# A change to a kernel

A Trainium2 kernel in raw Bass for eight cores. Each change is traced through the code before it is run; then its result is given, and at the end why.

## The inputs

From the reference program:

~~~python
D_MODEL = 2048
BATCH = 8
SEQ = 2048
DEPTH = 1
HEAD_DIM = 64
N_Q_HEADS = D_MODEL // HEAD_DIM
N_KV_HEADS = 4
GQA_GROUP = N_Q_HEADS // N_KV_HEADS
WINDOW = 128
GLA_HEADS = 4
GLA_DK = (D_MODEL // 2) // GLA_HEADS
GLA_DV = D_MODEL // GLA_HEADS
GLA_GATE_RANK = 16
GLA_GATE_NORMALIZER = 16.0
GLA_CHUNK = 64
FFN_HIDDEN = ((8 * D_MODEL // 3 + 255) // 256) * 256
RMS_EPS = 1e-6
MASK_VALUE = -1e30
IN_WIDTHS = (
    N_Q_HEADS * HEAD_DIM,
    N_KV_HEADS * HEAD_DIM,
    N_KV_HEADS * HEAD_DIM,
    GLA_HEADS * GLA_DK,
    GLA_HEADS * GLA_DK,
    GLA_HEADS * GLA_DV,
    GLA_GATE_RANK,
    GLA_HEADS * GLA_DV,
    D_MODEL,
    D_MODEL,
)
D_IN = sum(IN_WIDTHS)
kernel_name = "hybrid_swa_sink_gla_swiglu_block"
def setup_inputs(seed: int = 0) -> dict:
    key = jax.random.key(seed)
    ks = jax.random.split(key, 14)
    f32 = jnp.float32
    def normal(k, shape, scale):
        return jax.random.normal(k, shape, f32) * scale
    return {
        "x": jax.random.normal(ks[0], (BATCH, SEQ, D_MODEL), f32),
        "norm1_w": 1.0 + normal(ks[1], (DEPTH, D_MODEL), 0.02),
        "w_in": normal(ks[2], (DEPTH, D_MODEL, D_IN), D_MODEL ** -0.5),
        "gla_gate_w2": normal(ks[3], (DEPTH, GLA_GATE_RANK, GLA_HEADS * GLA_DK), GLA_GATE_RANK ** -0.5),
        "gla_gate_b": normal(ks[4], (DEPTH, GLA_HEADS * GLA_DK), 0.02),
        "attn_sinks": normal(ks[5], (DEPTH, N_Q_HEADS), 0.5),
        "gla_norm_w": 1.0 + normal(ks[6], (DEPTH, GLA_DV), 0.02),
        "w_out": normal(ks[7], (DEPTH, D_MODEL, D_MODEL), D_MODEL ** -0.5),
        "norm2_w": 1.0 + normal(ks[8], (DEPTH, D_MODEL), 0.02),
        "w_ffn_gate": normal(ks[9], (DEPTH, D_MODEL, FFN_HIDDEN), D_MODEL ** -0.5),
        "w_ffn_up": normal(ks[10], (DEPTH, D_MODEL, FFN_HIDDEN), D_MODEL ** -0.5),
        "w_ffn_down": normal(ks[11], (DEPTH, FFN_HIDDEN, D_MODEL), FFN_HIDDEN ** -0.5),
        "final_norm_w": 1.0 + normal(ks[12], (D_MODEL,), 0.02),
    }
~~~

## The kernel

This version passes the check below. Parts that the changes do not touch are left out, as marked.

~~~python
import numpy as np
import concourse.bass as bass
import concourse.mybir as mybir
from collections import deque
from concourse.bass_utils import run_bass_kernel_spmd
F32 = mybir.dt.float32
BF16 = mybir.dt.bfloat16
AF = mybir.ActivationFunctionType
ALU = mybir.AluOpType
D = 2048
T = 2048
HT = 1024
NTL = HT // 128
KC = D // 128
FF = 5632
HC = FF // 128
# ... lines 17 to 19 left out
EPS = 1e-6
NEG = -30000.0
KB = 1024
CELL = 256
RING = 4
PIECES = (15, 15, 14)
# ... lines 26 to 28 left out
class Sched:
# ... lines 30 to 36 left out
    def op(self, eng, fn, reads=(), writes=(), dma=False, chan=None):
        o = Op()
        o.eng = eng
        o.fn = fn
        o.is_dma = dma
        o.inc = 16 if dma else 1
        o.chan = ("dma", chan) if dma else eng
        o.signal = bool(dma)
        o.count = None
        best = {}
        def add(d):
            if (not d.is_dma) and (not dma) and d.eng == eng and eng == "pe":
                return
            b = best.get(d.chan)
            if b is None or d.seq > b.seq:
                best[d.chan] = d
        for r in reads:
            w = self.last_w.get(r)
            if w is not None:
                add(w)
            if isinstance(r, tuple) and r[0] == "ps":
                for rd in self.readers.get(r, {}).values():
                    if rd.eng != eng:
                        add(rd)
        for r in writes:
            w = self.last_w.get(r)
            if w is not None:
                add(w)
            for rd in self.readers.get(r, {}).values():
                add(rd)
        o.deps = list(best.values())
        lst = self.chan_ops.setdefault(o.chan, [])
        o.seq = len(lst)
        lst.append(o)
        wset = set(writes)
        for r in wset:
            self.last_w[r] = o
            self.readers[r] = {}
        for r in reads:
            if r not in wset:
                self.readers.setdefault(r, {})[o.chan] = o
        self.streams[eng].append(o)
        return o
    def finalize_on(self, eng, ops):
        self.final_waits.append((eng, list(ops)))
    def emit(self):
# ... lines 83 to 92 left out
        for chan, ops in self.chan_ops.items():
# ... lines 94 to 100 left out
            if any_sig:
                sems[chan] = nc.alloc_semaphore(name="sm%d" % nsem)
# ... lines 103 to 107 left out
        with nc.Block() as block:
            for e in ENGS:
# ... lines 110 to 113 left out
                def body(engine, stream=stream, fin=fin):
                    known = {}
                    for o in stream:
                        for d in o.deps:
                            if known.get(d.chan, 0) >= d.count:
                                continue
                            engine.wait_ge(sems[d.chan], d.count)
                            known[d.chan] = d.count
                        ins = o.fn(engine)
                        if o.signal:
                            ins.then_inc(sems[o.chan], o.inc)
                    for d in fin:
                        if known.get(d.chan, 0) >= d.count:
                            continue
                        engine.wait_ge(sems[d.chan], d.count)
# ... lines 129 to 134 left out
        self.off = off
# ... lines 136 to 151 left out
    def k(self, r0=0, r1=None, c0=0, c1=None):
        r1 = self.rows if r1 is None else r1
        c1 = self.w if c1 is None else c1
        out = []
        for r in range(r0, r1):
            b0 = self.off + (r * self.w + c0) * self.es
            b1 = self.off + (r * self.w + c1) * self.es
            out.extend(range(b0 // CELL, (b1 + CELL - 1) // CELL))
        return out
    def f(self, c0, c1):
        b0 = self.off + c0 * self.es
        b1 = self.off + c1 * self.es
        return list(range(b0 // CELL, (b1 + CELL - 1) // CELL))
# ... lines 165 to 167 left out
def build_nc():
    nc = bass.Bass("TRN2", target_bir_lowering=False)
    S = Sched(nc)
    def din(name, shape):
        return nc.dram_tensor(name, list(shape), F32, kind="ExternalInput").ap()
# ... lines 173 to 185 left out
    mk = din("mk", [128, 2, 512])
# ... lines 187 to 198 left out
    def alloc(name, shape, dt, at=None):
        seen[name] = seen.get(name, 0) + 1
        nm = "%s%d" % (name, seen[name])
        if at is None:
            at = cur[0]
            b = Buf(nc, nm, base, at, shape, dt)
            cur[0] = (b.end + CELL - 1) // CELL * CELL
        else:
            b = Buf(nc, nm, base, at, shape, dt)
        assert b.end <= TOTAL, (shape, at, b.end)
        return b
# ... lines 210 to 220 left out
    wsl = [alloc("wsl", [KC, 512], BF16) for _ in range(RING)]
    X = alloc("X", [KC, HT], BF16)
    mT = alloc("mT", [KC, HT], BF16)
    M0 = cur[0]
    MSZ = TOTAL - M0
    assert MSZ >= 76 * KB, MSZ
    ffT = alloc("ffT", [HC, HT], BF16, at=mT.off)
    yX = alloc("yX", [4, D], F32, at=X.off)
    W0 = M0 + 56 * KB
# ... lines 230 to 233 left out
    a_pT = [[alloc("a_pT", [512], BF16, at=c + (12 + b * 4 + j) * KB) for j in range(4)] for b in range(2)]
    a_q = [alloc("a_q", [4, 512], BF16, at=M0 + 40 * KB), alloc("a_q", [4, 512], BF16, at=c + 20 * KB)]
    a_sg = [alloc("a_sg", [4, 512], BF16, at=M0 + 44 * KB), alloc("a_sg", [4, 512], BF16, at=c + 24 * KB)]
    a_tmp = [alloc("a_tmp", [512], F32, at=c + (28 + 2 * j) * KB) for j in range(2)]
    a_t1 = alloc("a_t1", [512], F32, at=c + 32 * KB)
    a_t2 = alloc("a_t2", [512], F32, at=c + 34 * KB)
    maskb = alloc("maskb", [2, 512], BF16, at=c + 36 * KB)
    Sst = [alloc("Sst", [2, 512], F32, at=c + 4 * KB * j) for j in range(2)]
    Sbf = [alloc("Sbf", [2, 512], BF16, at=c + 8 * KB + 2 * KB * j) for j in range(2)]
    g_v = [alloc("g_v", [512], BF16, at=c + (12 + j) * KB) for j in range(4)]
    g_rs = [alloc("g_rs", [512], BF16, at=c + (16 + j) * KB) for j in range(4)]
    g_tmp = [alloc("g_tmp", [512], F32, at=c + (20 + 2 * j) * KB) for j in range(2)]
    g_S2 = [alloc("g_S2", [512], F32, at=c + (24 + 2 * j) * KB) for j in range(2)]
    g_G = [alloc("g_G", [512], BF16, at=c + (28 + j) * KB) for j in range(2)]
    g_ktok = [alloc("g_ktok", [256], BF16, at=c + 30 * KB + 512 * j) for j in range(2)]
    g_attm = [alloc("g_attm", [128], BF16, at=c + 31 * KB + 256 * j) for j in range(2)]
    g_sc = [alloc("g_sc", [3, 2, 8], F32, at=M0 + 75 * KB + 512 + 256 * j) for j in range(2)]
    qd = alloc("qd", [2, HT], BF16, at=M0 + 40 * KB)
    ki = alloc("ki", [2, HT], BF16, at=M0 + 44 * KB)
    eg = alloc("eg", [2, 512], F32, at=M0 + 48 * KB)
    ei = alloc("ei", [2, 512], F32, at=M0 + 52 * KB)
    gm_ = alloc("gm_", [2, 512], F32, at=M0 + 56 * KB)
    gl_ = alloc("gl_", [2, 512], F32, at=M0 + 60 * KB)
    w2b = alloc("w2b", [1024], F32, at=M0 + 64 * KB)
    glrT = alloc("glrT", [HT], F32, at=M0 + 68 * KB)
    gnws = alloc("gnws", [512], F32, at=M0 + 72 * KB)
    scanm = alloc("scanm", [512], BF16, at=M0 + 74 * KB)
    tril = alloc("tril", [128], F32, at=M0 + 75 * KB)
# ... lines 262 to 267 stand in the diff
    xn0 = [alloc("xn0", [D], BF16, at=M0 + 4 * KB * j) for j in range(9)]
    ps = [nc.alloc_psum_tensor("ps%d" % i, [128, 512], F32) for i in range(8)]
    pools = {"m": [0, 1, 2], "s": [3, 4, 5, 6, 7]}
    pix = {"m": 0, "s": 0}
    def bank(p):
        lst = pools[p]
        b = lst[pix[p] % len(lst)]
        pix[p] += 1
        return b
    def trview(b):
        return ps[b][:, 0:256].bitcast(BF16).rearrange("p (a b) -> p a b", a=4)
    stc = [0]
    def scol():
        j = stc[0] % 128
        stc[0] += 1
        return stat.ap[:, j:j + 1], [("st", j)]
    wlist = []
    WQ = {"issued": 0, "used": 0}
    def wkeys(slot, part, nparts):
        return [("w", slot, q) for q in range(4) if q % nparts == part]
    def issue_load():
        i = WQ["issued"]
        if i >= len(wlist):
            return
        slot = i % RING
        parts = wlist[i]
        for p, (dst_fn, src) in enumerate(parts):
            S.op("pool", (lambda e, dst_fn=dst_fn, src=src, slot=slot: e.dma_start(out=dst_fn(wsl[slot].ap), in_=src)),
                 writes=wkeys(slot, p, len(parts)), dma=True, chan=("w", slot, p))
        WQ["issued"] = i + 1
    def take():
        i = WQ["used"]
        WQ["used"] = i + 1
        return i % RING
    def full(w_, src, c0, n=512):
        return [((lambda d, n=n: d[:, :, 0:n]), src[:, :, c0:c0 + n])]
    def wres(slot):
        return [("w", slot, q) for q in range(4)]
    def mm(mms, reads, writes):
        def fn(e):
            ins = None
            for (o_, l_, r_, s0, s1) in mms:
                ins = e.matmul(o_, lhsT=l_, rhs=r_, start=s0, stop=s1)
            return ins
        return S.op("pe", fn, reads=reads, writes=writes)
    def act(out_ap, in_ap, func, reads, writes, **kw):
        S.op("act", lambda e: e.activation(out=out_ap, in_=in_ap, func=func, **kw), reads=reads, writes=writes)
    def tt(eng, out_ap, a, b, op, reads, writes):
        S.op(eng, lambda e: e.tensor_tensor(out=out_ap, in0=a, in1=b, op=op), reads=reads, writes=writes)
    def stt(out_ap, a, sc, b, op0, op1, reads, writes):
        S.op("dve", lambda e: e.scalar_tensor_tensor(out=out_ap, in0=a, scalar=sc, in1=b, op0=op0, op1=op1),
             reads=reads, writes=writes)
    def ts(eng, out_ap, a, s1, s2, op0, op1, reads, writes):
        if s2 is None:
            S.op(eng, lambda e: e.tensor_scalar(out=out_ap, in0=a, scalar1=s1, scalar2=None, op0=op0), reads=reads,
                 writes=writes)
        else:
            S.op(eng, lambda e: e.tensor_scalar(out=out_ap, in0=a, scalar1=s1, scalar2=s2, op0=op0, op1=op1),
                 reads=reads, writes=writes)
    def copy(eng, out_ap, in_ap, reads, writes):
        if eng == "act":
            S.op("act", lambda e: e.copy(out=out_ap, in_=in_ap), reads=reads, writes=writes)
        else:
            S.op(eng, lambda e: e.tensor_copy(out=out_ap, in_=in_ap), reads=reads, writes=writes)
    def memset(eng, ap, v, writes):
# ... lines 333 to 341 stand in the diff
    chain_q = deque()
    side_q = deque()
    def step(q):
        while q:
            try:
                next(q[0])
# ... lines 348 to 356 stand in the diff
                pass
    cst_tmp = alloc("cst_tmp", [2, 128], F32, at=W0)
    S.op("sp", lambda e: e.dma_start(out=nw.ap[:, 0, :], in_=n1), writes=["nw"], dma=True, chan="c0")
    S.op("sp", lambda e: e.dma_start(out=cst_tmp.ap, in_=cst), writes=cst_tmp.all, dma=True, chan="c2")
    S.op("sp", lambda e: e.dma_start(out=nw.ap[:, 1, :], in_=n2), writes=["nw2"], dma=True, chan="c1")
    S.op("sp", lambda e: e.dma_start(out=sinkexp.ap, in_=sink_l), writes=["sinkexp"], dma=True, chan="c3")
    copy("dve", identb.ap, cst_tmp.ap[:, 0, :], cst_tmp.all, ["identb"])
    memset("dve", pconst.ap[:, 0:1], -0.5, ["pconst"])
    memset("dve", onesb.ap, 1.0, ["onesb"])
    for half in range(2):
        wlist.append(full(0, w_in_v, O_AK))
        for kvh in range(4):
            wlist.append(full(0, w_in_v, O_AQ + kvh * 512))
            wlist.append(full(0, w_in_v, O_GA + kvh * 512))
        for h in range(4):
            wlist.append([((lambda d: d[:, :, 0:256]), w_in_v[:, :, O_GQ + h * 256:O_GQ + (h + 1) * 256]),
                          ((lambda d: d[:, :, 256:512]), w_in_v[:, :, O_GK + h * 256:O_GK + (h + 1) * 256])])
            wlist.append(full(0, w_in_v, O_GV + h * 512))
            wlist.append(full(0, w_in_v, O_GR + h * 512))
            wlist.append(full(0, w_in_v, O_GB + h * 512))
        for g in range(4):
            wlist.append(full(0, w_out_v, g * 512))
        for j in range(HC // 2):
            wlist.append([((lambda d: d[:, :, 0:256]), w_g_v[:, :, j * 256:(j + 1) * 256]),
                          ((lambda d: d[:, :, 256:512]), w_u_v[:, :, j * 256:(j + 1) * 256])])
        for g in range(4):
            k0 = 0
            for np_ in PIECES:
                wlist.append([((lambda d, np_=np_: d[:, 0:np_, :]), w_d_v[:, k0:k0 + np_, g * 512:(g + 1) * 512])])
                k0 += np_
# ... lines 387 to 394 stand in the diff
                ins = None
                for j in range(4):
                    k = q * 4 + j
                    ins = e.transpose(out=tv[:, j, :], in_=src[:, k * 128:(k + 1) * 128], identity=identb.ap)
                return ins
            S.op("pe", tr, reads=src_k + ["identb"], writes=[("ps", b)])
            sc = nw.ap[:, nwi, q * 4:(q + 1) * 4].unsqueeze(2).to_broadcast([128, 4, 128])
            tt("dve", X.ap[:, q * 4:(q + 1) * 4, t * 128:(t + 1) * 128], tv, sc, ALU.mult,
               [("ps", b), "nw", "nw2"], X.k(q * 4, q * 4 + 4, t * 128, (t + 1) * 128))
    def norm1_load(half, t, buf):
        r0 = half * HT + t * 128
        S.op("pool", lambda e: e.dma_start(out=buf.ap, in_=x[r0:r0 + 128, :]), writes=buf.all, dma=True,
             chan=("xn", buf.off))
    def norm1_tile(half, t, buf):
        ss, ssk = scol()
        S.op("act", lambda e: e.activation(out=X.ap[:, :, t * 128:(t + 1) * 128],
                                           in_=buf.ap.rearrange("p (a b) -> p a b", a=KC), func=AF.Square,
                                           accum_out=ss), reads=buf.all, writes=xk(t) + ssk)
        r, rk = rstd_pool(ss, ssk, D)
        yield
        ts("dve", buf.ap, buf.ap, r, None, ALU.mult, None, buf.all + rk, buf.all)
        yield
        transposes(buf.ap, buf.all, t, 0)
        yield
    def grp_feat(slot, c0, m, tb, evac):
        b = bank("m")
        mm([(ps[b][0:m, :], wsl[slot].ap[:, k, c0:c0 + m], X.ap[:, k, tb * 512:(tb + 1) * 512], k == 0, k == KC - 1)
# ... lines 422 to 452 left out
    def proj_unit(u, slots):
        kvh, tb = u
        st_ = (kvh * 2 + tb) % 2
# ... lines 456 to 480 left out
    def att_unit(half, u):
        kvh, tb = u
        st_ = (kvh * 2 + tb) % 2
# ... lines 484 to 486 left out
        def front(n):
            kbs = kbs_of(n)
            buf = n % 2
            items = []
            for half_ in range(2):
                hs = slice(half_ * 64, half_ * 64 + 64)
# ... lines 493 to 503 left out
        def back(n):
            kbs = kbs_of(n)
            buf = n % 2
# ... lines 507 to 532 left out
    def gates_pre(h, tb):
        for dk in range(2):
# ... lines 535 to 541 left out
        act(gl_.flat, gl_.flat, AF.Exp, gl_.all, gl_.all, scale=-1.0)
        act(gl_.flat, gl_.flat, AF.Ln, gl_.all, gl_.all, bias=1.0)
        yield
        tt("dve", gm_.flat, gm_.flat, gl_.flat, ALU.subtract, gm_.all + gl_.all, gm_.all)
        for dk in range(2):
            S.op("dve", lambda e, dk=dk: e.tensor_tensor_scan(out=gl_.ap[:, dk, :], data0=scanm.ap,
                                                              data1=gm_.ap[:, dk, :], initial=0.0, op0=ALU.mult,
                                                              op1=ALU.add),
                 reads=scanm.all + gm_.k(dk, dk + 1), writes=gl_.k(dk, dk + 1))
# ... lines 551 to 555 left out
    def gates_fin(h, tb):
        sc = g_sc[h % 2]
        act(eg.flat, gm_.flat, AF.Exp, gm_.all, eg.all, scale=1.0 / 16)
        act(ei.flat, gm_.flat, AF.Exp, gm_.all, ei.all, scale=-1.0 / 16)
        for j, (src, col) in enumerate(((gl_, 127), (gm_, 127), (gl_, 63))):
            v = src.flat.rearrange("p (a b c) -> p a b c", a=2, b=4)[:, :, :, col]
            act(sc.ap[:, j, :, tb * 4:(tb + 1) * 4], v, AF.Exp, src.all, [("gsc", h % 2, j, tb)], scale=1.0 / 16)
    def gates_side(h):
        for _ in gates_pre(h, 0):
            yield
        gates_fin(h, 0)
        yield
        for _ in gates_pre(h, 1):
            yield
    def s_init(half, h):
        st_ = Sst[h % 2]
        if half == 0:
            memset("pool", st_.flat, 0.0, st_.all)
        else:
            spdma(st_.flat, sd[h], [("sd", h)], st_.all, ("sl", h % 2))
    def chain_pair(half, h, t0):
        st_, sb_ = Sst[h % 2], Sbf[h % 2]
        sc = g_sc[h % 2]
        def c1(t):
            tb = t // 4
            cs = slice(t * 128, (t + 1) * 128)
            qk = qd.k(0, 2, t * 128, (t + 1) * 128)
            kk = ki.k(0, 2, t * 128, (t + 1) * 128)
            if half * NTL + t > 0:
# ... lines 585 to 590 stand in the diff
            am = g_attm[t % 2]
            tt("dve", am.ap, ps[b][:, 0:128], tril.ap, ALU.mult, [("ps", b)] + tril.all, am.all)
            b2 = bank("s")
            tv = trview(b2)
            def tr(e):
                ins = None
                for dk in range(2):
                    ins = e.transpose(out=tv[:, dk, :], in_=ki.ap[:, dk, cs], identity=identb.ap)
                return ins
            S.op("pe", tr, reads=kk + ["identb"], writes=[("ps", b2)])
            kt = g_ktok[t % 2]
            copy("act", kt.ap, tv[:, 0:2, :].rearrange("p a b -> p (a b)"), [("ps", b2)], kt.all)
        def c2(t):
# ... lines 604 to 606 left out
            bo = bank("s")
            first = half * NTL + t == 0
            l = [(ps[bo][:, :], am.ap, v.ap, True, first)]
            rd = am.all + v.all
            if not first:
                for dk in range(2):
                    l.append((ps[bo][:, :], qd.ap[:, dk, cs], sb_.ap[:, dk, :], False, dk == 1))
                rd = rd + qd.k(0, 2, t * 128, (t + 1) * 128) + sb_.all
            mm(l, rd, [("ps", bo)])
            G = g_G[t % 2]
# ... lines 617 to 631 stand in the diff
            stt(G.ap, ps[bo][:, :], r, rs.ap, ALU.mult, ALU.mult, [("ps", bo)] + rk + rs.all, G.all)
        def c3(t):
            G = g_G[t % 2]
            b = bank("s")
            tv = trview(b)
            def tr(e):
                ins = None
                for j in range(4):
                    ins = e.transpose(out=tv[:, j, :], in_=G.ap[:, j * 128:(j + 1) * 128], identity=identb.ap)
                return ins
            S.op("pe", tr, reads=G.all + ["identb"], writes=[("ps", b)])
            mk_ = mT.k(h * 4, h * 4 + 4, t * 128, (t + 1) * 128)
            mv = mT.ap[:, h * 4:(h + 1) * 4, t * 128:(t + 1) * 128]
            tt("dve", mv, tv, mv, ALU.add, [("ps", b)] + mk_, mk_)
        a, b_ = t0, t0 + 1
        c1(a)
        yield
        c2(a)
        yield
# ... lines 651 to 658 stand in the diff
            spdma(sd[h], st_.flat, st_.all, [("sd", h)], ("ss", h % 2))
        yield
    def gla_head(half, h):
        slot = take()
        for tb in range(2):
            for dk in range(2):
                def evq(b, dk=dk, tb=tb):
                    stt(qd.ap[:, dk, tb * 512:(tb + 1) * 512], ps[b][:, :], 1.0 / 16, eg.ap[:, dk, :], ALU.mult,
                        ALU.mult, [("ps", b)] + eg.k(dk, dk + 1), qd.k(dk, dk + 1, tb * 512, (tb + 1) * 512))
                grp_feat(slot, dk * 128, 128, tb, evq)
                tick()
            for dk in range(2):
                def evk(b, dk=dk, tb=tb):
                    tt("dve", ki.ap[:, dk, tb * 512:(tb + 1) * 512], ps[b][:, :], ei.ap[:, dk, :], ALU.mult,
                       [("ps", b)] + ei.k(dk, dk + 1), ki.k(dk, dk + 1, tb * 512, (tb + 1) * 512))
                grp_feat(slot, 256 + dk * 128, 128, tb, evk)
                if tb == 1 and dk == 1:
                    issue_load()
                tick()
            if tb == 0:
                gates_fin(h, 1)
        drain(chain_q)
        if h == 0 and half == 0:
            copy("pool", kprev.ap, kT.ap[:, :, HT - 128:HT], kT.k(0, 4, HT - 128, HT), kprev.all)
            copy("pool", vprev.ap, vT.ap[:, NTL - 1, :].rearrange("p (a b) -> p a b", a=4), vT.k(NTL - 1, NTL),
# ... lines 684 to 688 left out
        for p in range(4):
            if p > 0:
                chain_q.append(chain_pair(half, h, 2 * p - 2))
            for t in (2 * p, 2 * p + 1):
                def evv(b, t=t):
                    copy("act", g_v[t % 4].ap, ps[b][:, :], [("ps", b)], g_v[t % 4].all)
                grp_tok(sv, 0, 512, t, evv)
                if t == NTL - 1:
                    issue_load()
                tick()
            for t in (2 * p, 2 * p + 1):
                def evr(b, t=t):
# ... lines 701 to 703 left out
                    stt(rs.ap, tmp.ap, 1.0, ps[b][:, :], ALU.add, ALU.mult, tmp.all + [("ps", b)], rs.all)
                grp_tok(sr, 0, 512, t, evr)
                if t == NTL - 1:
                    issue_load()
                tick()
            for t in (2 * p, 2 * p + 1):
                def evb(b, t=t):
                    tmp = g_tmp[t % 2]
                    rs = g_rs[t % 4]
                    act(tmp.ap, ps[b][:, :], AF.Tanh, [("ps", b)], tmp.all, scale=0.5)
                    stt(rs.ap, tmp.ap, 1.0, rs.ap, ALU.add, ALU.mult, tmp.all + rs.all, rs.all)
                    tt("pool", rs.ap, rs.ap, gnws.ap, ALU.mult, rs.all + gnws.all, rs.all)
                grp_tok(sb2, 0, 512, t, evb)
                if t == NTL - 1:
                    issue_load()
                tick()
# ... lines 720 to 730 stand in the diff
    def norm2_tile(t):
        s_, sk_ = scol()
        S.op("dve", lambda e: e.tensor_reduce(out=s_, in_=ssb.ap[:, t * 4:t * 4 + 4], axis=mybir.AxisListType.X,
                                              op=ALU.add),
             reads=[("ss", t, g) for g in range(4)], writes=sk_)
# ... lines 736 to 742 stand in the diff
        slots = {}
        def xload(i):
# ... lines 745 to 813 stand in the diff
        S.op("dve", lambda e: e.tensor_reduce(out=s_, in_=ssb.ap[:, 32 + t * 4:32 + t * 4 + 4],
# ... lines 815 to 850 stand in the diff
        hs = hsl[j]
        keep = half == 1 and t >= 4
        if keep:
            dst = yX.ap[:, t - 4, g * 512:(g + 1) * 512]
            dk_ = yX.k(t - 4, t - 3, g * 512, (g + 1) * 512)
        else:
            dst, dk_ = hs.ap, hs.all
        tt("dve", dst, ps[b][:, :], hs.ap, ALU.add, [("ps", b)] + hs.all, dk_)
        jk = silu[t % 3]
# ... lines 860 to 935 stand in the diff
         writes=wres(0), dma=True, chan=("w", 0, 0))
    WQ["issued"] = 1
    S.op("pool", lambda e: e.dma_start(out=glrw.ap, in_=w_in_v[:, :, O_GLR:O_GLR + 16]), writes=["glrw"], dma=True,
         chan="glrw")
    for t in range(4, 8):
        norm1_load(0, t, xn0[t])
    for _ in range(3):
        issue_load()
    for t in range(4):
        for _ in norm1_tile(0, t, xn0[t]):
            pass
    for half in range(2):
        if half == 0:
            def n1b():
                for t in range(4, 8):
# ... lines 951 to 961 stand in the diff
        if half == 0:
            act(sinkexp.ap, sinkexp.ap, AF.Exp, ["sinkexp"], ["sinkexp"])
# ... lines 964 to 971 stand in the diff
            slots = (take(), take())
            for tb in range(2):
                proj_unit((kvh, tb), slots)
                drain(chain_q)
                chain_q.append(att_unit(half, (kvh, tb)))
            if kvh == 2:
                side_q.append(gates_side(0))
        drain(side_q)
        for h in range(4):
            gla_head(half, h)
        wout_stage(half)
        ffn_gu(half)
        drain(side_q)
        down_stage(half)
    S.finalize_on("sp", out_dmas)
    S.emit()
    return nc
def _consts():
# ... lines 990 to 994 left out
    mk = np.zeros((128, 2, 512), np.float32)
    mprev = np.where(j > i, 0.0, NEG).astype(np.float32)
    mcur = np.where(j <= i, 0.0, NEG).astype(np.float32)
    mk[:, 0, :] = np.tile(mprev, (1, 4))
    mk[:, 1, :] = np.tile(mcur, (1, 4))
# ... lines 1000 to 1002 left out
def make_in_maps(inputs, ncores=8):
    f = lambda a: np.ascontiguousarray(np.asarray(a, dtype=np.float32))
    x = f(inputs["x"])
    cst, mk = _consts()
# ... lines 1007 to 1038 left out
~~~

## The check

Each version is built for the chip and then run in the instruction-level simulator with its race detector on. The run must end, and the outputs must be finite and agree with the reference within bounds. A version can fail by a data race, a semaphore race, a deadlock, NaN or inf, wrong values, a read of memory that it has not written, or a refusal by the build. The simulator fills memory that was never written with NaN and refuses most reads of bytes that still belong to an earlier tile.

## Change 1, to the kernel above

~~~diff
--- before.py
+++ after.py
@@ -262,6 +262,7 @@
     hboff = [48, 52, 32, 36, 40, 44, 24, 28]
     hb = [alloc("hb", [D], BF16, at=M0 + o_ * KB) for o_ in hboff]
     hsl = [alloc("hsl", [512], F32, at=W0 + 3 * KB + 2 * KB * j) for j in range(4)]
+    hw = [alloc("hw", [512], F32, at=W0 + 3 * KB + 2 * KB * j) for j in range(8)]
     silu = [alloc("silu", [512], BF16, at=W0 + KB * j) for j in range(3)]
     xnr = [alloc("xnr", [D], BF16, at=W0 + 11 * KB + 4 * KB * j) for j in range(2)]
     fnw_sb = alloc("fnw_sb", [D], F32, at=W0 + 11 * KB)
@@ -333,9 +334,9 @@
         S.op(eng, lambda e: e.memset(ap, v), writes=writes)
     def spdma(out_ap, in_ap, reads, writes, chan):
         return S.op("sp", lambda e: e.dma_start(out=out_ap, in_=in_ap), reads=reads, writes=writes, dma=True, chan=chan)
-    def rstd_pool(ss_ap, ss_k, n):
+    def rstd_pool(ss_ap, ss_k, n, f=1.0):
         t_ap, t_k = scol()
-        ts("pool", t_ap, ss_ap, 1.0 / n, EPS, ALU.mult, ALU.add, ss_k, t_k)
+        ts("pool", t_ap, ss_ap, f / n, f * EPS, ALU.mult, ALU.add, ss_k, t_k)
         r_ap, r_k = scol()
         tt("pool", r_ap, t_ap, pconst.ap[:, 0:1], ALU.pow, t_k + ["pconst"], r_k)
         return r_ap, r_k
@@ -348,9 +349,25 @@
                 return
             except StopIteration:
                 q.popleft()
+    par = []
     def tick():
         step(chain_q)
         step(side_q)
+        for gen in list(par):
+            try:
+                next(gen)
+            except StopIteration:
+                par.remove(gen)
+    def drain_par():
+        while par:
+            for gen in list(par):
+                try:
+                    next(gen)
+                except StopIteration:
+                    par.remove(gen)
+    def sleep(n):
+        for _ in range(n):
+            yield
     def drain(q):
         while q:
             for _ in q.popleft():
@@ -387,8 +404,8 @@
     def xk(t):
         return X.k(0, KC, t * 128, (t + 1) * 128)
     XTB = [sum([xk(t) for t in range(tb * 4, tb * 4 + 4)], []) for tb in range(2)]
-    def transposes(src, src_k, t, nwi, gap=False):
-        for q in range(4):
+    def transposes(src, src_k, t, nwi, qs=(0, 1, 2, 3)):
+        for q in qs:
             b = bank("s")
             tv = trview(b)
             def tr(e, q=q, tv=tv):
@@ -585,6 +602,10 @@
                 for dk in range(2):
                     act(sb_.ap[:, dk, :], st_.ap[:, dk, :], AF.Copy, st_.k(dk, dk + 1) + [("gsc", h % 2, 2, tb)],
                         sb_.k(dk, dk + 1), scale=sc.ap[:, 2, dk, t:t + 1])
+            for dk in range(2):
+                s2 = g_S2[dk]
+                ts("pool", s2.ap, st_.ap[:, dk, :], sc.ap[:, 0, dk, t:t + 1], None, ALU.mult, None,
+                   st_.k(dk, dk + 1) + [("gsc", h % 2, 0, tb)], s2.all)
             b = bank("s")
             mm([(ps[b][:, 0:128], ki.ap[:, dk, cs], qd.ap[:, dk, cs], dk == 0, dk == 1) for dk in range(2)], qk + kk,
                [("ps", b)])
@@ -617,15 +638,13 @@
             ss, ssk = scol()
             S.op("act", lambda e: e.activation(out=G.ap, in_=ps[bo][:, :], func=AF.Square, accum_out=ss),
                  reads=[("ps", bo)], writes=G.all + ssk)
-            r, rk = rstd_pool(ss, ssk, 512)
+            r, rk = rstd_pool(ss, ssk, 512, 16.0)
             bus = []
             for dk in range(2):
                 bu = bank("s")
                 bus.append(bu)
                 mm([(ps[bu][:, :], kt.ap[:, dk * 128:(dk + 1) * 128], v.ap, True, True)], kt.all + v.all, [("ps", bu)])
                 s2 = g_S2[dk]
-                ts("pool", s2.ap, st_.ap[:, dk, :], sc.ap[:, 0, dk, t:t + 1], None, ALU.mult, None,
-                   st_.k(dk, dk + 1) + [("gsc", h % 2, 0, tb)], s2.all)
                 stt(st_.ap[:, dk, :], ps[bu][:, :], sc.ap[:, 1, dk, t:t + 1], s2.ap, ALU.mult, ALU.add,
                     [("ps", bu), ("gsc", h % 2, 1, tb)] + s2.all, st_.k(dk, dk + 1))
             rs = g_rs[t % 4]
@@ -651,8 +670,8 @@
         c1(b_)
         yield
         c2(b_)
+        yield
         c3(a)
-        yield
         yield
         c3(b_)
         if t0 == NTL - 2 and half == 0:
@@ -720,11 +739,6 @@
             drain(chain_q)
         drain(side_q)
         chain_q.append(chain_pair(half, h, NTL - 2))
-    RS = {"i": 0}
-    def rslot():
-        j = RS["i"] % 4
-        RS["i"] += 1
-        return j
     def hview(half, t, g):
         r0 = half * HT + t * 128
         return hd[r0:r0 + 128, g * 512:(g + 1) * 512]
@@ -736,7 +750,10 @@
         r, rk = rstd_pool(s_, sk_, D)
         yield
         ts("dve", hb[t].ap, hb[t].ap, r, None, ALU.mult, None, hb[t].all + rk, hb[t].all)
-        transposes(hb[t].ap, hb[t].all, t, 1)
+        yield
+        transposes(hb[t].ap, hb[t].all, t, 1, (0, 1))
+        yield
+        transposes(hb[t].ap, hb[t].all, t, 1, (2, 3))
         yield
     def wout_stage(half):
         seq = [(g, t) for g in range(4) for t in range(NTL)]
@@ -745,69 +762,75 @@
             if i >= len(seq):
                 return
             g, t = seq[i]
-            j = rslot()
-            slots[i] = j
             r0 = half * HT + t * 128
-            spdma(hsl[j].ap, x[r0:r0 + 128, g * 512:(g + 1) * 512], [], hsl[j].all, ("hl", j))
-        for i in range(3):
+            spdma(hw[i % 8].ap, x[r0:r0 + 128, g * 512:(g + 1) * 512], [], hw[i % 8].all, ("hl", i % 8))
+        def hstore(i):
+            if i < 0:
+                return
+            g, t = seq[i]
+            spdma(hview(half, t, g), hw[i % 8].ap, hw[i % 8].all, [("h", half, t, g)], ("hs", i % 8))
+        for i in range(6):
             xload(i)
         slot = None
         for i, (g, t) in enumerate(seq):
             if t == 0:
                 slot = take()
-            if g == 0 and t == 4:
+            if g == 0 and t == 6:
                 drain(chain_q)
             b = bank("m")
             mm([(ps[b][:, :], mT.ap[:, k, t * 128:(t + 1) * 128], wsl[slot].ap[:, k, :], k == 0, k == KC - 1)
                 for k in range(KC)], wres(slot) + mT.k(0, KC, t * 128, (t + 1) * 128), [("ps", b)])
             if t == NTL - 1:
                 issue_load()
-            xload(i + 3)
-            hs = hsl[slots[i]]
+            if i >= 2:
+                xload(i + 4)
+            hs = hw[i % 8]
             tt("dve", hs.ap, ps[b][:, :], hs.ap, ALU.add, [("ps", b)] + hs.all, hs.all)
-            spdma(hview(half, t, g), hs.ap, hs.all, [("h", half, t, g)], ("hs", slots[i]))
+            hstore(i - 1)
             hk = hb[t].f(g * 512, (g + 1) * 512)
             ssc = ssb.ap[:, t * 4 + g:t * 4 + g + 1]
             S.op("act", lambda e, hs=hs, t=t, g=g, ssc=ssc: e.activation(
                 out=hb[t].ap[:, g * 512:(g + 1) * 512], in_=hs.ap, func=AF.Square, accum_out=ssc),
                 reads=hs.all, writes=hk + [("ss", t, g)])
             copy("act", hb[t].ap[:, g * 512:(g + 1) * 512], hs.ap, hs.all, hk)
+            tick()
             if g == 3:
-                side_q.append(norm2_tile(t))
-            step(chain_q)
-            if g == 0:
-                step(chain_q)
-            step(side_q)
+                par.append(norm2_tile(t))
+        hstore(len(seq) - 1)
     def ffn_gu(half):
         n = [0]
-        for j in range(HC // 2):
-            slot = take()
-            if j == 1 and half == 1:
+        sls = [take(), take()]
+        order = [(j, sub, 0) for j in range(2) for sub in range(2)]
+        order += [(j, sub, 1) for j in range(2) for sub in range(2)]
+        order += [(j, sub, tb) for j in range(2, HC // 2) for sub in range(2) for tb in range(2)]
+        for j, sub, tb in order:
+            if (j, sub, tb) == (0, 0, 1):
+                drain_par()
+            if (j, sub, tb) == (2, 0, 0) and half == 1:
                 load_fnw()
                 for t in range(NTL):
-                    side_q.append(final_tile(0, t))
-            order = [(0, 0), (1, 0), (0, 1), (1, 1)] if j == 0 else [(0, 0), (0, 1), (1, 0), (1, 1)]
-            for sub, tb in order:
-                hc = j * 2 + sub
-                if (sub, tb) == (0, 1) and j == 0:
-                    drain(side_q)
-                bg, bu = bank("m"), None
-                mm([(ps[bg][:, :], wsl[slot].ap[:, k, sub * 128:(sub + 1) * 128],
-                     X.ap[:, k, tb * 512:(tb + 1) * 512], k == 0, k == KC - 1) for k in range(KC)],
-                   wres(slot) + XTB[tb], [("ps", bg)])
-                sl = silu[n[0] % 3]
-                n[0] += 1
-                act(sl.ap, ps[bg][:, :], AF.Silu, [("ps", bg)], sl.all)
-                tick()
-                bu = bank("m")
-                mm([(ps[bu][:, :], wsl[slot].ap[:, k, 256 + sub * 128:256 + (sub + 1) * 128],
-                     X.ap[:, k, tb * 512:(tb + 1) * 512], k == 0, k == KC - 1) for k in range(KC)],
-                   wres(slot) + XTB[tb], [("ps", bu)])
-                tt("dve", ffT.ap[:, hc, tb * 512:(tb + 1) * 512], ps[bu][:, :], sl.ap, ALU.mult,
-                   [("ps", bu)] + sl.all, ffT.k(hc, hc + 1, tb * 512, (tb + 1) * 512))
-                if (sub, tb) == (1, 1):
-                    issue_load()
-                tick()
+                    side_q.append(final_tile(t))
+            if (sub, tb) == (0, 0) and j >= 2:
+                sls.append(take())
+            slot = sls[j]
+            hc = j * 2 + sub
+            bg = bank("m")
+            mm([(ps[bg][:, :], wsl[slot].ap[:, k, sub * 128:(sub + 1) * 128],
+                 X.ap[:, k, tb * 512:(tb + 1) * 512], k == 0, k == KC - 1) for k in range(KC)],
+               wres(slot) + XTB[tb], [("ps", bg)])
+            sl = silu[n[0] % 3]
+            n[0] += 1
+            act(sl.ap, ps[bg][:, :], AF.Silu, [("ps", bg)], sl.all)
+            tick()
+            bu = bank("m")
+            mm([(ps[bu][:, :], wsl[slot].ap[:, k, 256 + sub * 128:256 + (sub + 1) * 128],
+                 X.ap[:, k, tb * 512:(tb + 1) * 512], k == 0, k == KC - 1) for k in range(KC)],
+               wres(slot) + XTB[tb], [("ps", bu)])
+            tt("dve", ffT.ap[:, hc, tb * 512:(tb + 1) * 512], ps[bu][:, :], sl.ap, ALU.mult,
+               [("ps", bu)] + sl.all, ffT.k(hc, hc + 1, tb * 512, (tb + 1) * 512))
+            if (sub, tb) == (1, 1):
+                issue_load()
+            tick()
     out_dmas = []
     def final_rstd(half, t):
         s_, sk_ = scol()
@@ -815,36 +838,47 @@
                                               axis=mybir.AxisListType.X, op=ALU.add),
              reads=[("ssy", t, g) for g in range(4)], writes=sk_)
         return rstd_pool(s_, sk_, D)
+    def final_stt(dst, dk_, r, rk, g):
+        stt(dst, dst, r, fnw_sb.ap[:, g * 512:(g + 1) * 512], ALU.mult, ALU.mult,
+            dk_ + rk + fnw_sb.f(g * 512, (g + 1) * 512), dk_)
+    def final_store(half, t, g, src, sk_, chan):
+        r0 = half * HT + t * 128
+        out_dmas.append(spdma(out[r0:r0 + 128, g * 512:(g + 1) * 512], src, sk_, [("out", half, t, g)], chan))
+    def final_tile(t):
+        r, rk = final_rstd(0, t)
+        for g in range(4):
+            spdma(hsl[g].ap, hview(0, t, g), [("h", 0, t, g)], hsl[g].all, ("hl", g))
+            yield
+        for _ in sleep(2):
+            yield
+        for g in range(4):
+            final_stt(hsl[g].ap, hsl[g].all, r, rk, g)
+            yield
+            final_store(0, t, g, hsl[g].ap, hsl[g].all, ("hs", g))
+        for _ in sleep(3):
+            yield
     tail_ring = []
-    def final_tile(half, t):
-        r, rk = final_rstd(half, t)
-        yield
-        r0 = half * HT + t * 128
+    def tail_loads(t):
+        for g in range(3):
+            q = (3 * t + g) % 8
+            spdma(tail_ring[q].ap, hview(1, t, g), [("h", 1, t, g)], tail_ring[q].all, ("tl", q))
+    def tail_final(t, hslot):
+        r, rk = final_rstd(1, t)
+        yield
         for g in range(4):
-            if half == 1:
-                j = 4 + g
-                hs = tail_ring[g]
+            if t >= 4:
+                src, sk_ = yX.ap[:, t - 4, g * 512:(g + 1) * 512], yX.k(t - 4, t - 3, g * 512, (g + 1) * 512)
+                ch = ("yo", t, g)
+            elif g == 3:
+                src, sk_, ch = hsl[hslot].ap, hsl[hslot].all, ("hs", hslot)
             else:
-                j = rslot()
-                hs = hsl[j]
-            spdma(hs.ap, hview(half, t, g), [("h", half, t, g)], hs.all, ("hl", j))
-            stt(hs.ap, hs.ap, r, fnw_sb.ap[:, g * 512:(g + 1) * 512], ALU.mult, ALU.mult,
-                hs.all + rk + fnw_sb.f(g * 512, (g + 1) * 512), hs.all)
-            od = spdma(out[r0:r0 + 128, g * 512:(g + 1) * 512], hs.ap, hs.all, [("out", half, t, g)], ("hs", j))
-            out_dmas.append(od)
-            if g % 2:
-                yield
-    def final_tile_sb(half, t):
-        r, rk = final_rstd(half, t)
-        yield
-        r0 = half * HT + t * 128
-        for g in range(4):
-            yk = yX.k(t - 4, t - 3, g * 512, (g + 1) * 512)
-            ya = yX.ap[:, t - 4, g * 512:(g + 1) * 512]
-            stt(ya, ya, r, fnw_sb.ap[:, g * 512:(g + 1) * 512], ALU.mult, ALU.mult,
-                yk + rk + fnw_sb.f(g * 512, (g + 1) * 512), yk)
-            od = spdma(out[r0:r0 + 128, g * 512:(g + 1) * 512], ya, yk, [("out", half, t, g)], ("yo", t, g))
-            out_dmas.append(od)
+                q = (3 * t + g) % 8
+                src, sk_, ch = tail_ring[q].ap, tail_ring[q].all, ("ts", q)
+            final_stt(src, sk_, r, rk, g)
+            final_store(1, t, g, src, sk_, ch)
+        if t in (0, 1):
+            yield
+            tail_loads(t + 2)
     def load_fnw():
         spdma(fnw_sb.ap, fnw, [], fnw_sb.all, "fnw")
     def down_evac(half, t, g, b, j):
@@ -860,76 +894,83 @@
         ssc = ssb.ap[:, 32 + t * 4 + g:32 + t * 4 + g + 1]
         S.op("act", lambda e: e.activation(out=jk.ap, in_=dst, func=AF.Square, accum_out=ssc), reads=dk_,
              writes=jk.all + [("ssy", t, g)])
-        if not keep:
+        if not keep and not (half == 1 and g == 3):
             spdma(hview(half, t, g), hs.ap, hs.all, [("h", half, t, g)], ("hs", j))
+    def norm1_bg():
+        for t in range(NTL):
+            buf = xnr[t % 2]
+            norm1_load(1, t, buf)
+            for _ in sleep(7):
+                yield
+            ss, ssk = scol()
+            S.op("act", lambda e: e.activation(out=X.ap[:, :, t * 128:(t + 1) * 128],
+                                               in_=buf.ap.rearrange("p (a b) -> p a b", a=KC), func=AF.Square,
+                                               accum_out=ss), reads=buf.all, writes=xk(t) + ssk)
+            r, rk = rstd_pool(ss, ssk, D)
+            for _ in sleep(2):
+                yield
+            ts("dve", buf.ap, buf.ap, r, None, ALU.mult, None, buf.all + rk, buf.all)
+            for _ in sleep(2):
+                yield
+            for q in range(4):
+                transposes(buf.ap, buf.all, t, 0, (q,))
+                yield
     def down_stage(half):
+        pools["m"], pools["s"] = [0, 1, 2, 3, 4], [5, 6, 7]
         seq = [(g, t) for g in range(4) for t in range(NTL)]
-        slots = {}
         def hload(i):
-            if i >= len(seq) or i in slots:
-                return
-            g, t = seq[i]
-            j = rslot()
-            slots[i] = j
-            spdma(hsl[j].ap, hview(half, t, g), [("h", half, t, g)], hsl[j].all, ("hl", j))
+            if i < len(seq):
+                g, t = seq[i]
+                spdma(hsl[i % 4].ap, hview(half, t, g), [("h", half, t, g)], hsl[i % 4].all, ("hl", i % 4))
         for i in range(3):
             hload(i)
+        offs = (0, PIECES[0], PIECES[0] + PIECES[1])
+        np3 = len(PIECES)
+        def part(p, t, b, slot):
+            np_, k0 = PIECES[p], offs[p]
+            mm([(ps[b][:, :], ffT.ap[:, k0 + q, t * 128:(t + 1) * 128], wsl[slot].ap[:, q, :],
+                 (p == 0 and q == 0), (p == np3 - 1 and q == np_ - 1)) for q in range(np_)],
+               wres(slot) + ffT.k(k0, k0 + np_, t * 128, (t + 1) * 128), [("ps", b)])
         for g in range(3):
-            k0 = 0
-            for p, np_ in enumerate(PIECES):
-                slot = take()
-                last = p == len(PIECES) - 1
-                for t in range(NTL):
-                    mm([(ps[t][:, :], ffT.ap[:, k0 + q, t * 128:(t + 1) * 128], wsl[slot].ap[:, q, :],
-                         (p == 0 and q == 0), (last and q == np_ - 1)) for q in range(np_)],
-                       wres(slot) + ffT.k(k0, k0 + np_, t * 128, (t + 1) * 128), [("ps", t)])
-                    if last:
-                        i = g * NTL + t
-                        if t == NTL - 1:
+            sl = [take() for _ in PIECES]
+            if g == 0 and half == 0:
+                side_q.append(norm1_bg())
+            for tg in (0, 4):
+                bs = [bank("m") for _ in range(4)]
+                for p in range(np3):
+                    for t in range(tg, tg + 4):
+                        part(p, t, bs[t - tg], sl[p])
+                        if tg == 4 and t == NTL - 1:
                             issue_load()
-                        down_evac(half, t, g, t, slots[i])
-                        hload(i + 3)
-                    elif t == NTL - 1:
-                        issue_load()
-                k0 += np_
+                        if p == np3 - 1:
+                            i = g * NTL + t
+                            down_evac(half, t, g, bs[t - tg], i % 4)
+                            hload(i + 3)
+                        tick()
         sl = [take() for _ in PIECES]
-        if half == 0:
-            for t in range(2):
-                norm1_load(1, t, xnr[t])
-            def n1side():
-                for t in range(NTL):
-                    for _ in norm1_tile(1, t, xnr[t % 2]):
-                        yield
-                    if t + 2 < NTL:
-                        norm1_load(1, t + 2, xnr[t % 2])
-            side_q.append(n1side())
-        else:
+        if half == 1:
             fr = [q for q in range(RING) if q not in sl][0]
-            tail_ring.extend([alloc("tail", [512], F32, at=wsl[fr].off + 2 * KB * q) for q in range(4)])
+            tail_ring.extend([alloc("tail", [512], F32, at=wsl[fr].off + 2 * KB * q) for q in range(8)])
             memset("pool", tail_ring[0].ap, 0.0, wres(fr) + sum([q.all for q in tail_ring], []))
+            tail_loads(0)
+            tail_loads(1)
         for t in range(NTL):
             b = bank("m")
-            k0 = 0
-            for p, np_ in enumerate(PIECES):
-                mm([(ps[b][:, :], ffT.ap[:, k0 + q, t * 128:(t + 1) * 128], wsl[sl[p]].ap[:, q, :],
-                     (p == 0 and q == 0), (p == len(PIECES) - 1 and q == np_ - 1)) for q in range(np_)],
-                   wres(sl[p]) + ffT.k(k0, k0 + np_, t * 128, (t + 1) * 128), [("ps", b)])
-                k0 += np_
+            for p in range(np3):
+                part(p, t, b, sl[p])
                 if t == NTL - 1:
                     issue_load()
                 if p < 2:
                     tick()
             i = 3 * NTL + t
-            down_evac(half, t, 3, b, slots[i])
+            down_evac(half, t, 3, b, i % 4)
+            if half == 1:
+                par.append(tail_final(t, i % 4))
+            tick()
             hload(i + 3)
-            tick()
-            if half == 1:
-                if t >= 4:
-                    side_q.append(final_tile_sb(half, t))
-                elif t == 3:
-                    for q in range(4):
-                        side_q.append(final_tile(half, q))
         drain(side_q)
+        drain_par()
+        pools["m"], pools["s"] = [0, 1, 2], [3, 4, 5, 6, 7]
     for t in range(4):
         norm1_load(0, t, xn0[t])
     S.op("pool", lambda e: e.dma_start(out=wsl[0].ap[:, :, :], in_=w_in_v[:, :, O_AK:O_AK + 512]),
@@ -951,11 +992,9 @@
                     for _ in norm1_tile(0, t, xn0[t]):
                         yield
             side_q.append(n1b())
-        mkt = alloc("mkt", [2, 512], F32, at=M0 + 48 * KB)
         memset("dve", glrT.ap[0:17, :], 1.0, glrT.all)
         S.op("sp", lambda e: e.dma_start(out=w2b.ap[0:17, :], in_=w2b_d), writes=w2b.all, dma=True, chan="w2b")
         S.op("sp", lambda e: e.dma_start(out=gnws.ap, in_=gnw), writes=gnws.all, dma=True, chan="gnw")
-        ts("dve", gnws.ap, gnws.ap, 0.25, None, ALU.mult, None, gnws.all, gnws.all)
         S.op("sp", lambda e: e.dma_start(out=tril.ap, in_=cst[:, 1, :]), writes=tril.all, dma=True, chan="tril")
         memset("dve", scanm.ap, 1.0, scanm.all)
         memset("dve", scanm.ap.rearrange("p (a b) -> p a b", a=4)[:, :, 0:1], 0.0, scanm.all)
@@ -964,8 +1003,7 @@
         kvs = take()
         kv_stage(half, 0, kvs)
         drain(side_q)
-        spdma(mkt.ap, mk, [], mkt.all, "mk")
-        copy("dve", maskb.ap, mkt.ap, mkt.all, maskb.all)
+        S.op("pool", lambda e: e.dma_start(out=maskb.ap, in_=mk), writes=maskb.all, dma=True, chan="mk")
         kv_stage(half, 1, kvs)
         issue_load()
         for kvh in range(4):
~~~

### Trace

1. The hunks, in order.
- `hw`: eight 2 KB slots from W0+3 KB. `rstd_pool` gains `f`.
- `par` list, `drain_par`, `sleep`; `tick` steps every generator in `par`.
- `transposes` takes `qs`.
- `chain_pair`: the `g_S2` scaling moves from c2 to c1, the GLA rstd uses f=16, and one yield moves before `c3(a)`.
- `rslot` removed. `norm2_tile` splits its transposes into two steps.
- `wout_stage`: hw ring, delayed `hstore`, chain drain at t=6.
- `ffn_gu`: j=0 and j=1 interleaved by tb.
- `final_tile` is rewritten; `tail_final`, `tail_loads`, `norm1_bg` are new. `down_stage` uses banks 0-4 as "m" and 5-7 as "s".
- gnws loses its 0.25 multiply; `maskb` is loaded by a casting DMA on pool.

2. Do the hw bytes fit and collide? W0 = M0+56 KB, so hw spans M0+59 to M0+75 KB; the assert gives MSZ >= 76 KB. It covers parts of gm_, gl_, w2b, glrT, gnws and scanm, and stops where tril (M0+75) begins. The last chain pair, live in wout, reads tril and g_sc (M0+75.5) but none of the covered buffers. All are rewritten in half 1 (`memset("dve", glrT.ap...`, the w2b and gnw DMAs, scanm memsets). `Buf` keys are byte cells, so the overlaps carry dependencies across names. Closed.

3. Arithmetic of f. (16·ss/512 + 16·EPS)^-0.5 is 0.25 times the old r. The product r·rs·gnws is the same as before with gnws unscaled. Equal.

4. Does `g_S2` in c1 see the right state? The order is c1(a), c2(a), c1(b_), c2(b_). c1(b_) follows the state update in c2(a), and c2(a) has consumed s2 by then. The chain queue steps only its head, so pairs do not interleave. `sc`, `st_` and `tb` are in scope in c1, and `tensor_scalar` on pool has only SBUF operands. G[t%2] survives until c3, because the next pair starts afterwards. The lines holding the `s_init` call are left out.

5. The last pair of a head runs in the next head's first ticks. Ticks 1-4 (tb=0) emit c1(6), c2(6), c1(7), c2(7); only then does tb=1 rewrite qd and ki columns 512-1023. The c3 steps read G and mT, not qd or ki. The moved yield shifts only `c3(a)`.

6. The last pair inside `wout_stage`, with one tick per unit: i=0 c1(6), i=1 c2(6), i=2 c1(7), i=3 c2(7), i=4 c3(6), i=5 c3(7), i=6 drain. Could hb overwrite live data? hb[4] (M0+40, qd) is first written at i=4 and hb[5] (ki) at i=5, both after c2(7). hb[6] and hb[7] are written at i=6 and i=7, after c3(7) has been emitted. The matmul at t=6 reads mT columns that c3(6) writes; the drain precedes it. Closed with no spare step.

7. The hw ring. Loads 0-5 come first; at i>=2, `xload(i + 4)`. At i=2, load 6 takes slot 6, new. At i=4, load 8 takes slot 0, whose `hstore(0)` was emitted at i=1. At i=15, load 19 takes slot 3, whose tile 11 was stored at i=12. Past 31, `xload` returns. The trailing `hstore(len(seq) - 1)` stores tile 31. Each next load on ("hl", q) waits for the store of its slot, so one DMA per semaphore is in flight. That satisfies the Trainium skill's DMA page, which says an intermediate count does not tell which bytes landed and asks for one semaphore per in-flight slot.

8. Does ffn at tb=0 start before X is written for t=3? `par.append(norm2_tile(3))` comes after the tick of i=27. Ticks 28-31 emit reduce and rstd, `ts`, transposes (0,1), transposes (2,3). All four are done before the first ffn matmul. Tiles 4-7 are finished by `drain_par` at (0,0,1). ffT rows 0-3 lie in the mT bytes, not in hb; rows reaching M0+24 KB start at hc=28.

9. Weight ring in ffn. Two slots are taken at once. `issue_load` fires at (0,1,1), after every j=0 matmul, and at (1,1,1) for j=1; each refill lands on the slot just finished, four indices on. From j=2, one take per j. In down, the issue at tg=4, t=7 for piece p follows both t groups of that piece.

10. Down banks. Four open groups in a five-bank pool: first trip four banks, second trip the fifth and three older ones. An older bank's first matmul has the evacuation as a reader of ("ps", b). Background transposes use banks 5-7 only. The PSUM page says a `first_mm` clears bits over the whole bank; each group has its own bank, so no open sum is cleared.

11. hsl slots are i%4. `hload(i+3)` hits slot (i-1)%4, whose evacuation, and any store by `down_evac`, were emitted one unit earlier. In half 1, g=3, t<4 the value is not stored but waits in hsl[t%4] for `tail_final`. For t=0: append, tick (rstd); at t=1, p=0, step 2 scales and stores; `hload(28)` into slot 0 comes at the end of t=1. For t=3: step 2 at t=4, p=0, then `hload(31)` into slot 3 at the end of t=4. The order holds.

12. Tail ring. Sixteen KB in wsl[fr]; the wlist has 63 entries per half, so the last three occupy slots 3, 0, 1 and fr is 2, with no load outstanding. The pool memset names `wres(fr)` and every tail cell, bridging the two kinds of key: it waits for the PE reads, and every load waits for it. Are reads ahead of loads? `tail_loads(2)` (q 6, 7, 0) is emitted at t=1, p=1; tile 2's scaling at t=3, p=0. `tail_loads(3)` (q 1, 2, 3) at t=2, p=1; tile 3's scaling at t=4. The reused q were stored in earlier steps. The h tiles with g<3, t<4 are still stored by `down_evac`. Filled in time.

13. `final_tile(t)` for half 0 reads the ssy columns of half 0; `drain(side_q)` precedes `down_stage(1)`, which rewrites them. fnw_sb overlays hw[4..7] after their stores, by keys, and xnr is unused in half 1.

14. `norm1_bg`: X is no longer read in half 0 once ffn has been emitted, and xnr (W0+11 to 19 KB) is clear of hsl. It has 15 yields per tile; the remainder is drained. The `stat` ring of 128 columns is far from wrapping within any r lifetime.

15. `maskb`: the pool DMA casts F32 to BF16, which the DMA page allows on GpSimd only, and pool is that queue. Shapes [128,2,512] match, and it is emitted before any attention unit. mkt has no other printed use.

16. Can the streams deadlock? `op` takes dependencies only from operations already created, and each engine emits in creation order, so no cycle can form. About sixteen new channels (tl, ts) keep semaphores below the 256 on the core, of which some are reserved.

17. Weighing: no fault followed to a failure. The riskiest new access is the ffn tb=0 read of X with no drain before it, closed by the four ticks of i=28 to 31; next is hb[4] over qd, closed by c2(7) at i=3. The forecast is a pass, with doubt left for the omitted lines.

Verdict before the run: it passes the check (chance of passing: 88 in 100).

### Result

The version read memory that it had not written, or went out of bounds.

~~~text
RuntimeError: Attempt to read data for sbuf tensor xnr2_139 (id: 102) accessed memory that's potentially conflicting with
  - hw7_133 (line 143, 
~~~

## Trying a fix

The message, cut after "line 143, ", refuses a read of `xnr2_139`, the second `xnr` buffer, over bytes of `hw7_133`, which is `hw[6]`. Both start at W0+15 KB. In `norm1_bg` the Square is a lambda that reads `t`, `buf` and `ss` when `emit` calls it, after the generator has ended with t=7 and `buf` = `xnr[1]`. Hence tile 0's Square already reads `xnr[1]`, while its declared reads and waits are for `xnr[0]`; `xnr[1]` still holds the `wout_stage` data. The removed `norm1_tile` calls gave each tile its own parameters; the inlined loop set off the fault. A repair must fix all three values at creation. The helper `act` does so through its arguments. The other printed lambdas added in loops use defaults or per-call locals.

~~~diff
--- before.py
+++ after.py
@@ -904,7 +904,6 @@
                 yield
             ss, ssk = scol()
-            S.op("act", lambda e: e.activation(out=X.ap[:, :, t * 128:(t + 1) * 128],
-                                               in_=buf.ap.rearrange("p (a b) -> p a b", a=KC), func=AF.Square,
-                                               accum_out=ss), reads=buf.all, writes=xk(t) + ssk)
+            act(X.ap[:, :, t * 128:(t + 1) * 128], buf.ap.rearrange("p (a b) -> p a b", a=KC), AF.Square,
+                buf.all, xk(t) + ssk, accum_out=ss)
             r, rk = rstd_pool(ss, ssk, D)
             for _ in sleep(2):
~~~

`act` receives the access patterns and `accum_out` evaluated for the current tile, so each Square reads the buffer named in its `reads` and writes its own X columns and its own statistic. The instruction, its engine and its dependencies stay as they were, and no memory or channel is added. The remaining risk is a later fault in half 1, such as the tail ring or the reuse of `hsl`, that the first error hid; their printed orders hold, so a pass is likely. Chance of passing: 88 in 100.

The patched version passed the check.

The run confirms that the stale read is gone and that no second fault shows in the check; the patched version was not run on a chip. The patch cures the fault and gives up nothing: generator, yields, keys and engine stay as they were. One claim of the try is too wide. The added lambda `e.dma_start(out=maskb.ap, in_=mk)` stands in the loop over `half` with neither defaults nor per-call locals; it is sound because no printed line of `build_nc` rebinds `maskb` or `mk`.

## Why change 1 failed

The rule is Python's: a lambda looks up its captured names when it is called, and `emit` makes that call in `ins = o.fn(engine)`, after `build_nc` has created every op. The keys in `reads` and `writes` are fixed at creation. Before the change `n1side` called `norm1_tile(1, t, xnr[t % 2])`, and each call frame held one tile's values.

The load of `xnr[1]` cannot come to the rescue: it stands later on pool, behind tile 0's `rstd_pool`, which waits for that Square. A chip would be harmed as well: by the code, tiles 0 to 6 never get their sum written to the column that `rstd_pool` reads.

The trace in hindsight. Step 14 went wrong. It checked that xnr is "clear of hsl", the 15 yields and the `stat` ring, and took the Square in `norm1_bg` to read the buffer that its `reads=buf.all` names. It never asked when the lambda's variables are looked up. Step 2 leaned on the same assumption: keys by byte cell "carry dependencies across names" only if the op touches the bytes it declares.

The printed code gives the warning: the Square in `wout_stage` binds `hs=hs, t=t, g=g, ssc=ssc` as defaults. In `norm1_bg` itself, `norm1_load`, `ts` and `transposes` bind their arguments at the call and are sound; the patched version puts the Square on the same footing through `act`. Step 14 also compared xnr with hsl only, though `hw[4]` to `hw[7]` fill the same W0+11 to W0+19 KB.

To carry over. Where a change moves a deferred lambda into a loop or a generator that loops, check that each variable it captures and the loop rebinds is bound per trip, by a default or a call frame, because the declared keys are fixed at creation and the captured names are not.
